# A change to a kernel

A Trainium2 kernel in raw Bass. Each change is traced through the code before it is run; then its result is given, and at the end why.

## The inputs

From the reference program:

~~~python
D_MODEL = 1024
BATCH = 1
SEQ = 1024
DEPTH = 1
GRID_W = 64
CTX_LEN = 256
HEAD_DIM = 64
N_Q_HEADS = 12
N_KV_HEADS = 4
Q_PER_KV = N_Q_HEADS // N_KV_HEADS
ATTN_WIDTH = N_Q_HEADS * HEAD_DIM
KV_WIDTH = N_KV_HEADS * HEAD_DIM
N_FOURIER_GROUPS = 4
FOURIER_GROUP_DIM = 64
FOURIER_WIDTH = N_FOURIER_GROUPS * FOURIER_GROUP_DIM
MIX_WIDTH = FOURIER_WIDTH + ATTN_WIDTH
IN_WIDTH = FOURIER_WIDTH + ATTN_WIDTH + 2 * KV_WIDTH
Q_BLOCK = 128
ROPE_BASE = 10000.0
N_EXPERTS = 16
EC_CAPACITY_FACTOR = 2
D_EXPERT = 2048
N_MOD = 6
NORM_EPS = 1e-6
kernel_name = "hymba_fnet_gqa_ec_moe_dit"
_drawn_inputs = setup_inputs
def setup_inputs(seed: int = 0) -> dict:
    key = jax.random.key(seed)
    ks = jax.random.split(key, 20)
    f32 = jnp.float32
    nrm = lambda k, shp, s: jax.random.normal(k, shp, f32) * s
    return {
        "x": nrm(ks[0], (BATCH, SEQ, D_MODEL), 1.0),
        "c": nrm(ks[1], (BATCH, D_MODEL), 1.0),
        "ctx": nrm(ks[2], (BATCH, CTX_LEN, D_MODEL), 1.0),
        "c_ctx": nrm(ks[3], (D_MODEL,), 1.0),
        "w_mod": nrm(ks[4], (DEPTH, D_MODEL, N_MOD * D_MODEL), 0.5 * D_MODEL ** -0.5),
        "b_mod": nrm(ks[5], (DEPTH, N_MOD * D_MODEL), 0.02),
        "norm_mix_g": 1.0 + nrm(ks[6], (DEPTH, D_MODEL), 0.1),
        "norm_ffn_g": 1.0 + nrm(ks[7], (DEPTH, D_MODEL), 0.1),
        "w_in": nrm(ks[8], (DEPTH, D_MODEL, IN_WIDTH), D_MODEL ** -0.5),
        "w_four": nrm(ks[9], (DEPTH, N_FOURIER_GROUPS, FOURIER_GROUP_DIM, FOURIER_GROUP_DIM), FOURIER_GROUP_DIM ** -0.5),
        "q_norm_g": 1.0 + nrm(ks[10], (DEPTH, HEAD_DIM), 0.1),
        "k_norm_g": 1.0 + nrm(ks[11], (DEPTH, HEAD_DIM), 0.1),
        "w_out": nrm(ks[12], (DEPTH, MIX_WIDTH, D_MODEL), MIX_WIDTH ** -0.5),
        "w_router": nrm(ks[13], (DEPTH, D_MODEL, N_EXPERTS), D_MODEL ** -0.5),
        "w_gate": nrm(ks[14], (DEPTH, N_EXPERTS, D_MODEL, D_EXPERT), D_MODEL ** -0.5),
        "w_up": nrm(ks[15], (DEPTH, N_EXPERTS, D_MODEL, D_EXPERT), D_MODEL ** -0.5),
        "w_down": nrm(ks[16], (DEPTH, N_EXPERTS, D_EXPERT, D_MODEL), D_EXPERT ** -0.5),
        "final_norm_g": 1.0 + nrm(ks[17], (D_MODEL,), 0.1),
    }
def setup_inputs(seed=0):
    import zlib
    import numpy as np
    out = dict(_drawn_inputs(seed))
    spreads = {}
    factors = {'ctx': 8.0,
     'c_ctx': 3.504,
     'b_mod': 4.156,
     'norm_mix_g': 4.409,
     'norm_ffn_g': 3.05,
     'q_norm_g': 8.0,
     'k_norm_g': 8.0}
    for name, (base, spread) in spreads.items():
        noise = np.random.default_rng([zlib.crc32(name.encode()), seed]).standard_normal(out[name].shape)
        drawn = base * np.exp(spread * noise) if base else spread * noise
        out[name] = __import__('jax').numpy.asarray(drawn.astype(out[name].dtype))
    for name, factor in factors.items():
        out[name] = (out[name] * factor).astype(out[name].dtype)
    return out
~~~

## The kernel

This version passes the check below. Parts that the changes do not touch are left out, as marked.

~~~python
from contextlib import ExitStack
import numpy as np
import concourse.bass as bass
from concourse import mybir
P = 128
D = 1024
N = 1024
L = 256
HD = 64
NQ, NKV = 12, 4
REP = NQ // NKV
FG, FD = 4, 64
FW = FG * FD
QW, KW = NQ * HD, NKV * HD
IN = FW + QW + 2 * KW
QK = QW + KW
NH = NQ + NKV
E = 16
DE = 2048
CAP = 2 * N // E
GRID = 64
EPS = 1e-6
ROOT = float(D) ** 0.5
KD = D // P
# ... lines 25 to 31 stand in the diff
F32 = mybir.dt.float32
F32R = mybir.dt.float32r
U32 = mybir.dt.uint32
ALU = mybir.AluOpType
ACT = mybir.ActivationFunctionType
AX = mybir.AxisListType.X
# ... lines 38 to 46 stand in the diff
    chan = np.stack([np.kron(two, np.cos(a) * scale), np.kron(two, -np.sin(a) * scale),
                     np.kron(two, np.sin(a) * scale)]).astype(np.float32)
    half = HD // 4
    freqs = (10000.0 ** (-np.arange(half, dtype=np.float32) / np.float32(half))).astype(np.float32)
    pos = np.arange(N)
    ang = [np.float32(p)[:, None] * freqs[None] for p in (pos // GRID, pos % GRID)]
    cos = np.concatenate([f(x.astype(np.float32)) for x in ang for f in (np.cos, np.cos)], 1)
    sin = np.concatenate([s * np.sin(x.astype(np.float32)) for x in ang for s in (-1, 1)], 1)
    rope = np.stack([cos, sin]).astype(np.float32)
    return {"dft": dft, "chan": chan, "rope": rope}
def expert_weights(w_gate, w_up, w_down):
    j = DE // UC
    g, u = (w.reshape(E, 2, KD // 2, P, j, UC).transpose(0, 4, 1, 3, 2, 5).reshape(E, j, 2, P, KD * UC // 2) for w in (w_gate, w_up))
    d = w_down.reshape(E, j, 2, UC // P // 2, P, D).transpose(0, 1, 2, 4, 3, 5).reshape(E, j, 2, P, UC // P // 2 * D)
    return np.stack([g, u, d], axis=2)
def build(nc, a, out):
    ctx = ExitStack()
    def dram(name, shape, dt):
        return nc.dram_tensor(name, shape, dt, kind="Internal").ap()
    def sem(name):
        return ctx.enter_context(nc.semaphore(name))
    def sb(name, shape, dt=F32, where=ctx):
        return where.enter_context(nc.sbuf_tensor(name, shape, dt))
    x_d = a["x"].rearrange("b (t p) d -> (b t) p d", p=P)
    ctx_d = a["ctx"].rearrange("b (t p) d -> (b t) p d", p=P)
    out_d = out.rearrange("b (t p) d -> (b t) p d", p=P)
    w_mod = a["w_mod"][0].rearrange("(k p) n -> p k n", p=P)
    w_in = a["w_in"][0].rearrange("(k p) n -> p k n", p=P)
    def row(v):
        return v.partition_broadcast(P)
    q_d = dram("q_scratch", [TL, P, NQ * 2 * P], F32)
    h2_d = dram("h2_scratch", [N, D], F32)
    acc_d = dram("acc_scratch", [N, D], F32)
    with ctx:
        psum = ctx.enter_context(nc.psum_tensor("banks", [P, 8, 512], F32))
        ident = sb("ident", [P, P])
        ones = sb("ones", [P, P])
        rows = sb("rows", [P, 4, D])
        G1, SH2, SC2, G2 = range(4)
        aff = sb("aff", [E, N])
        eps_c = sb("eps_c", [P, 2])
        K = ExitStack()
        ks = sb("ks", [P, NKV, KEYS], F32R, K)
        vs = sb("vs", [P, TS, NKV, 2, HD], F32R, K)
        f_tok = sb("f_tok", [P, TL, FW], F32, K)
        y_t = sb("y_t", [P, 2, N], F32, K)
        A = ExitStack()
        unit = [sb(f"unit{i}", [P, KD, UM], F32, A) for i in range(2)]
        win = sb("win", [P, KD, IN], F32, A)
        vec = sb("vec", [5 * KD, P], F32, A)
        c_sig = sb("c_sig", [P, KD, 2], F32, A)
        bg_col = sb("bg_col", [P, 3 * KD], F32, A)
        bm_col, g_col = bg_col[:, 0:2 * KD], bg_col[:, 2 * KD:3 * KD]
        mod_col = sb("mod_col", [P, 2, 2, KD], F32, A)
        xt = sb("xt", [P, D], F32, A)
        xn = sb("xn", [P, D], F32, A)
        junk = sb("junk", [P, D], mybir.dt.bfloat16, A)
        ht = [sb(f"ht{i}", [P, KD, P], F32, A) for i in range(2)]
        stat = sb("stat", [P, 4], F32, A)
        prj = sb("prj", [P, IN], F32, A)
        g_qk = sb("g_qk", [P, 2, HD], F32, A)
        rope = sb("rope", [P, 2, TL, HD], F32, A)
        sq = sb("sq", [P, QK], F32, A)
        ss = sb("ss", [P, 4, NH], F32, A)
        qkn = sb("qkn", [P, QK], F32, A)
        rot = sq
        c_wide = xt[:, :].rearrange("p (k n) -> p k n", n=P)
        hlq = sb("hlq", [P, NQ, 2, 2, HD], F32R, A)
        hlk = sb("hlk", [P, NKV, 2, HD], F32R, A)
        qst = sb("qst", [P, NQ, 2, P], F32, A)
        c_rows = qst[0:2, :, :, :].rearrange("p h a n -> p (h a n)")
        row_unit = [unit[i][:, :, :] for i in range(2)] + [win[:, :, i * UM:(i + 1) * UM] for i in range(6)]
        s = {n: sem(n) for n in (
            "ident_done", "f_done", "small_in", "tables_in", "vec_t", "silu_done", "wide_done", "c_row_done", "c_col_done", "cols_done",
            "win_in", "win_kv_in", "x_in", "ss_done", "rstd_done", "xn_done", "xT_done", "hTa", "hTb", "proj_done",
            "prj_done", "pool_qk", "ss16_done", "rstd16_done", "hl_done", "pool_v", "v_done", "qkt_done",
            "qkt_act", "qkt_dve", "q_out", "row_mm", "row_done", "unit_used", "norm_row_in",
            "mean_done", "dve_order", "pool_order", "eps_done")}
        unit_in = [sem(f"unit_in{i}") for i in range(2)]
        row_in = [sem(f"row_in{i}") for i in range(8)]
# ... lines 127 to 142 left out
        XT, PJ, QT = 0, 2, 5
# ... lines 144 to 146 left out
        with nc.Block() as block:
            @block.sync
            def _(sp):
# ... lines 150 to 193 left out
                sp.wait_ge(s["q_out"], 16 * (TL + 1))
            @block.gpsimd
            def _(pool):
# ... lines 197 to 206 left out
                def prep(n, par, kind):
                    pool.wait_ge(s["ss_done"], n + 1)
                    after(pool, s["xn_done"], n)
                    pool.tensor_tensor(stat[:, 1:2], stat[:, 0:1], eps_c[:, 1:2], ALU.add).then_inc(s["mean_done"], 1)
                    pool.wait_ge(s["mean_done"], n + 1)
                    pool.tensor_tensor(stat[:, 2:3], stat[:, 1:2], eps_c[:, 0:1], ALU.pow).then_inc(s["rstd_done"], 1)
                def norm(n, par, kind):
# ... lines 214 to 217 left out
                    pool.tensor_tensor(sq[:, c0:QK], prj[:, FW + c0:FW + QK], prj[:, FW + c0:FW + QK], ALU.mult).then_inc(s["pool_qk"], 1)
                    pool.tensor_copy(vs[:, n, :, 0, :], prj[:, FW + QK:IN].rearrange("p (h d) -> p h d", d=HD)).then_inc(s["pool_v"], 1)
                    if kind == "lat":
                        pool.tensor_copy(f_tok[:, n - TC, :], prj[:, 0:FW]).then_inc(s["f_done"], 1)
                    pool.wait_ge(s["ss16_done"], n + 1)
                    after(pool, s["hl_done"], n)
                    pool.tensor_tensor(ss[:, 1, h0:NH], ss[:, 0, h0:NH], ss[:, 3, h0:NH], ALU.add).then_inc(s["eps_done"], 1)
# ... lines 225 to 228 left out
            def _(act):
# ... lines 230 to 233 left out
                for u in range(NC_UNITS):
                    act.wait_ge(s["unit_used"], u + 1)
                    act.activation(c_rows[:, u * UM:(u + 1) * UM], psum[0:2, u % 2, 0:UM], ACT.Copy).then_inc(s["c_row_done"], 1)
# ... lines 237 to 240 left out
                def turn(n, par, kind):
# ... lines 242 to 250 left out
                def two(n, par, kind):
                    act.wait_ge(s["proj_done"], n + 1)
                    c0 = 0 if kind == "lat" else FW + QW
# ... lines 254 to 258 left out
                    act.activation(prj[:, c0:IN], pj[:, c0:IN], ACT.Copy).then_inc(s["prj_done"], 1)
                def three(n, par, kind):
                    base = (n - TC) * QTG + TC
                    if kind == "ctx":
                        act.wait_ge(s["qkt_done"], n + 1)
                        act.activation(ks[:, 0:2, bass.ds(n * P, P)],
                                       psum[:, QT, 0:2 * P].rearrange("p (h n) -> p h n", n=P), ACT.Copy).then_inc(s["qkt_act"], 4)
                        return
                    act.wait_ge(s["q_out"], (n - TC + 1) * 16)
                    for j in range(0, QTG, 2):
# ... lines 269 to 272 left out
                        act.activation(dst, src, ACT.Copy).then_inc(s["qkt_act"], 1)
                pipeline(act, ((three, -2), (turn, 1), (prep, 2), (two, 0)))
            @block.vector
            def _(dve):
# ... lines 277 to 285 left out
                for j in range(2):
                    dve.tensor_tensor(mod_col[:, 1, j, :], cols[:, 0, j, :], bg_col[:, 0:KD], ALU.add)
                    link(dve.tensor_tensor(mod_col[:, 0, j, :], cols[:, 1, j, :], bg_col[:, KD:2 * KD], ALU.add))
                    i = dve.scalar_tensor_tensor(out=mod_col[:, 0, j, :], in0=mod_col[:, 0, j, :], scalar=1.0,
                                                 in1=g_col, op0=ALU.add, op1=ALU.mult)
# ... lines 291 to 293 left out
                CH = {"lat": 5, "ctx": 2}
# ... lines 295 to 298 left out
                def turn(n, par, kind):
# ... lines 300 to 302 left out
                    for k in range(KD // 2, KD):
                        i = dve.tensor_scalar(ht[par][:, k, :], psum[:, XT + 1, (k - KD // 2) * P:(k - KD // 2 + 1) * P],
                                              mod_col[:, 0, j, k:k + 1], mod_col[:, 1, j, k:k + 1], ALU.mult, ALU.add)
                    i.then_inc(s["hTb"], 1)
                def norm(n, par, kind):
# ... lines 308 to 329 left out
                    dve.tensor_tensor(vs[:, n, :, 1, :], hv(prj[:, FW + QK:IN]), vs[:, n, :, 0, :].bitcast(F32), ALU.subtract)
                    if kind == "lat":
                        dve.tensor_tensor(hv(qkn[:, 0:QW]), hv(prj[:, FW:FW + QW]),
                                          g_qk[:, 0, :].unsqueeze(1).broadcast_to([P, NQ, HD]), ALU.mult)
                    dve.tensor_tensor(hv(qkn[:, QW:QK]), hv(prj[:, FW + QW:FW + QK]),
                                      g_qk[:, 1, :].unsqueeze(1).broadcast_to([P, NKV, HD]), ALU.mult).then_inc(s["v_done"], 1)
                    dve.wait_ge(s["pool_qk"], n + 1)
                    dve.tensor_reduce(ss[:, 0, h0:NH], hv(sq[:, c0:QK]), AX, ALU.add).then_inc(s["ss16_done"], 1)
# ... lines 338 to 341 left out
                    if kind == "lat":
# ... lines 343 to 352 left out
                        chain(dve.tensor_tensor(rot[:, :], rot[:, :], qkn[:, :], ALU.add))
# ... lines 354 to 362 left out
                    if kind == "lat":
                        dve.tensor_tensor(hlq[:, :, 1, :, :], vq, hlq[:, :, 0, :, :].bitcast(F32), ALU.subtract)
                    dve.tensor_tensor(hlk[:, :, 1, :], hv(v[:, QW:QK]), hlk[:, :, 0, :].bitcast(F32), ALU.subtract).then_inc(s["hl_done"], 1)
# ... lines 366 to 378 left out
                pipeline(dve, ((three, -2), (turn, 1), (norm, -1), (prep, 2)))
                dve.wait_ge(s["norm_row_in"], 32)
                end = first_order + TC * CH["ctx"] + TL * CH["lat"]
                order[0] = end
                for u in range(NR_UNITS):
                    r = rows[:, u * UM // D, u * UM % D:u * UM % D + UM]
                    dve.wait_ge(s["row_mm"], u + 1)
                    i = dve.tensor_tensor(r, psum[:, ROW_BANKS[u % 6], 0:UM], r, ALU.add).then_inc(s["row_done"], 1)
                dve.wait_ge(s["row_done"], NR_UNITS)
                dve.scalar_tensor_tensor(out=rows[:, SC2, :], in0=rows[:, SC2, :], scalar=1.0, in1=xn[:, :],
                                         op0=ALU.add, op1=ALU.mult).then_inc(s["row_done"], 1)
# ... lines 390 to 392 left out
            def _(pe):
# ... lines 394 to 397 left out
                for u in range(NC_UNITS):
                    pe.wait_ge(unit_in[u % 2], 16 * (u // 2 + 1))
                    if u >= 2:
                        pe.wait_ge(s["c_row_done"], u - 1)
                    for k in range(KD):
                        i = pe.matmul(psum[0:2, u % 2, 0:UM], c_sig[:, k, :], unit[u % 2][:, k, :],
                                      start=(k == 0), stop=(k == KD - 1))
                    i.then_inc(s["unit_used"], 1)
                pe.wait_ge(s["c_row_done"], NC_UNITS)
                for b in range(2 * KD):
                    i = pe.transpose(psum[:, 7, 2 * b:2 * b + 2], c_rows[:, b * P:(b + 1) * P], ident[0:2, 0:2])
                i.then_inc(s["c_col_done"], 1)
                def turn(n, par, kind):
                    pe.wait_ge(s["xn_done"], n + 1)
                    after(pe, s["hTa"], n)
                    after(pe, s["hTb"], n)
                    for k in range(KD):
                        i = pe.transpose(psum[:, XT + k // 4, (k % 4) * P:(k % 4 + 1) * P], xn[:, k * P:(k + 1) * P], ident[:, :])
                        if k % 4 == 3:
                            i.then_inc(s["xT_done"], 1)
                def two(n, par, kind):
                    pe.wait_ge(s["hTa"], n + 1)
                    pe.wait_ge(s["hTb"], n + 1)
                    if isinstance(n, int) and n in (0, TC):
                        pe.wait_ge(s["win_kv_in" if n == 0 else "win_in"], 16 if n == 0 else 32)
                    after(pe, s["prj_done"], n)
                    for c in ((1, 0, 2) if kind == "lat" else (2,)):
                        for k in range(KD):
                            i = pe.matmul(psum[:, PJ + c, :], ht[par][:, k, :], win[:, k, c * 512:(c + 1) * 512],
                                          start=(k == 0), stop=(k == KD - 1))
                    i.then_inc(s["proj_done"], 1)
                def mod_row(u):
                    if u == 0:
                        pe.wait_ge(s["wide_done"], 1)
                        pe.wait_ge(s["hTa"], TS)
                        pe.wait_ge(s["hTb"], TS)
                    if u == 3:
                        pe.wait_ge(s["prj_done"], TS)
                    pe.wait_ge(row_in[u % 8], 16 * (u // 8 + 1))
                    if u >= 6:
                        pe.wait_ge(s["row_done"], u - 5)
                    for k in range(KD):
                        i = pe.matmul(psum[:, ROW_BANKS[u % 6], 0:UM], c_wide[:, k, :], row_unit[u % 8][:, k, :],
                                      start=(k == 0), stop=(k == KD - 1))
                    i.then_inc(s["row_mm"], 1)
                def three(n, par, kind):
                    if isinstance(n, int) and n == TS - 1:
                        for u in range(EARLY):
                            mod_row(u)
                    pe.wait_ge(s["hl_done"], n + 1)
                    q32 = hlq[:, :, :, :, :].rearrange("p h a b d -> p (h a b d)").bitcast(F32)
                    k32 = hlk[:, :, :, :].rearrange("p h a d -> p (h a d)").bitcast(F32)
                    for j in range(QTG if kind == "lat" else 1):
                        if j == 0:
                            after(pe, s["qkt_act"], n * 4)
                            after(pe, s["qkt_dve"], n * 4)
                        elif j % 2 == 0:
                            pe.wait_ge(s["qkt_act"], n * 4 + j // 2)
                        elif j > 1:
                            pe.wait_ge(s["qkt_dve"], n * 4 + j // 2)
                        for b in range(4):
                            if j == 0:
                                src = k32[:, b * P:(b + 1) * P]
                            else:
                                src = q32[:, (4 * (j - 1) + b) * P:(4 * (j - 1) + b + 1) * P]
                            bank, col = (QT + b // 2, b % 2) if kind == "ctx" else (QT + j % 2, b)
                            i = pe.transpose(psum[:, bank, col * P:(col + 1) * P], src, ident[:, :])
                        i.then_inc(s["qkt_done"], 1)
                pipeline(pe, ((three, -2), (turn, 1), (two, 0)))
                for u in range(EARLY, NR_UNITS):
                    mod_row(u)
        A.close()
        nc_phase_b(nc, ctx, sem, sb, a, K, psum, ident, ones, rows, aff, eps_c, ks, vs, f_tok, y_t,
                   q_d, h2_d, acc_d, x_d)
        K.close()
        nc_phase_m(nc, ctx, sem, sb, a, psum, ident, rows, aff, eps_c, h2_d, acc_d, out_d)
def after(eng, sem_, v):
    if not (isinstance(v, int) and v <= 0):
        eng.wait_ge(sem_, v)
def nc_phase_b(nc, ctx, sem, sb, a, K, psum, ident, ones, rows, aff, eps_c, ks, vs, f_tok, y_t,
# ... lines 478 to 510 stand in the diff
            act.wait_ge(s["wf_zero"], 1)
            for g in range(FG):
                h = g % 2
                act.dma_start(wf[h * FD:(h + 1) * FD, g // 2, h * FD:(h + 1) * FD], a["w_four"][0, g]).then_inc(s["chan_in"], 16)
# ... lines 515 to 549 stand in the diff
    wrt = sb("wrt", [P, KD, E], F32, B)
    qt = sb("qt", [P, NQ, 2, P], F32R, B)
    pr = [sb(f"pr{i}", [P, KEYS], F32, B) for i in range(6)]
    pth = sb("pth", [P, 4, REP * P], F32R, B)
    ptl = sb("ptl", [P, 4, REP * P], F32R, B)
    diag = [sb(f"diag{i}", [P, REP, P], F32, B) for i in range(2)]
    rbc = sb("rbc", [P, REP * P], F32, B)
    oth = sb("oth", [P, REP * P], F32, B)
    osum = sb("osum", [P, REP * P], F32, B)
    mix = sb("mix", [P, KD, P], F32, B)
    mx = sb("mx", [P, NQ, 4], F32, B)
    nb = sb("nb", [P, NQ], F32, B)
    den = sb("den", [P, NQ, 4], F32, B)
    rden = sb("rden", [P, NQ], F32, B)
    xr = sb("xr", [P, D], F32, B)
    x2 = sb("x2", [P, D], F32, B)
    h2 = sb("h2", [P, D], F32, B)
    junk2 = sb("junk2", [P, D], F32, B)
    h2t = sb("h2t", [P, KD, P], F32, B)
    st2 = sb("st2", [P, 4], F32, B)
    lg = sb("lg", [P, 4, E], F32, B)
    s = {n: sem("b_" + n) for n in (
        "w_in", "s_done", "nb_done", "exp_done", "t_done", "hi_done", "lo_done", "pv_done", "osum_done",
        "rden_done", "diag_done", "misc_mm", "misc_free", "oth_done", "mix_done", "ymix_done", "x_in",
        "x2_done", "ss_done", "rstd_done", "mean", "h2a", "h2b", "h2_out", "x2_out", "neg_done", "lexp",
        "dve_order", "op_sum")}
    q_in = [sem(f"b_q_in{g}") for g in range(NKV)]
    CH = [(0, 512), (512, 1024), (1024, KEYS)]
    NCH = len(CH)
    NS = NCH * NQ
    KT = TS
    NT = KT * NKV
    PTB, OB, MB = 4, 6, 7
    MISC0 = 2
    def misc(t, j):
        return j if isinstance(t, int) and t == 0 else MISC0 + 10 * (t - 1) + j
    def schedule(eng_step, eng):
        eng_step(0, False, True)
        eng_step(1, True, True)
        with eng.Fori(2, TL) as t:
            eng_step(t, True, True)
        eng_step(TL, True, False)
    def use_numbers(prev, cur):
        names = []
        if prev:
            names += ["R0", "R3", "OP0", "OP1"]
        if cur:
            names += ["R6"]
        if prev:
            names += ["HT0"]
        if cur:
            names += ["R9"]
        if prev:
            names += ["HT1", "RT", "AF"]
        return {n: i for i, n in enumerate(names)}
    def flushes(prev, cur):
        return {sl: sl // 3 - 2 for sl in (0, 3, 6, 9) if (prev if sl < 6 else cur)}
    def items(i, prev, cur):
        g = i // 3 - 1
        if (g < 0 and not prev) or (g >= 0 and not cur):
            return []
        lo, hi = ((0, 4), (4, 7), (7, 10))[i % 3]
        return [KT * g + k for k in range(lo, hi)]
    def behind(t, i, prev, cur):
        if i == 0:
            return (t - 1, NQ - 1) if prev else None
        return (t, i - 1) if cur else None
    with nc.Block() as block:
        @block.sync
        def _(sp):
            def queries(t):
                src = q_d[t].rearrange("p (g n) -> p g n", g=NKV)
                for g in range(NKV):
                    src_g = src[:, g, :]
                    if not (isinstance(t, int) and t == 0):
                        sp.wait_ge(s["s_done"], NS * (t - 1) + NCH * REP * (g + 1))
                    sp.dma_start(qt[:, REP * g:REP * (g + 1), :, :].rearrange("p h a n -> p (h a n)").bitcast(F32), src_g).then_inc(q_in[g], 16)
            queries(0)
            sp.dma_start(wrt[:, :, :], a["w_router"][0].rearrange("(k p) e -> p k e", p=P)).then_inc(s["w_in"], 16)
            wo = a["w_out"][0]
            for g in range(NKV):
                half = (g % 2) * HD
                sp.dma_start(wout[half:half + HD, 3 * (g // 2):3 * (g // 2) + REP, :],
                             wo[FW + g * REP * HD:FW + (g + 1) * REP * HD, :].rearrange("(r p) n -> p r n", p=HD)).then_inc(s["w_in"], 16)
            sp.dma_start(wout[:, 6:8, :], wo[0:FW, :].rearrange("(k p) n -> p k n", p=P)).then_inc(s["w_in"], 16)
# ... lines 635 to 645 left out
            sp.wait_ge(s["x2_out"], 16 * TL)
            sp.wait_ge(s["h2_out"], 16 * TL)
        @block.gpsimd
        def _(pool):
            def step(t, prev, cur):
                use = use_numbers(prev, cur)
                fl = flushes(prev, cur)
                if prev:
                    after(pool, s["x2_done"], 2 * (t - 1))
                    pool.tensor_copy(mix[:, 6:8, :], y_t[:, :, bass.ds((t - 1) * P, P)]).then_inc(s["ymix_done"], 1)
                for i in range(NQ):
# ... lines 657 to 665 left out
                    if prev and i == 8:
                        pool.wait_ge(s["h2a"], t)
                        pool.tensor_tensor(h2[:, :], h2[:, :], rows[:, SH2, :], ALU.add).then_inc(s["h2b"], 1)
# ... lines 669 to 677 left out
                    if prev and i == 6:
                        pool.wait_ge(s["ss_done"], t)
                        pool.tensor_tensor(st2[:, 1:2], st2[:, 0:1], eps_c[:, 1:2], ALU.add).then_inc(s["mean"], 1)
# ... lines 681 to 684 left out
        def _(act):
            def step(t, prev, cur):
                use = use_numbers(prev, cur)
                fl = flushes(prev, cur)
                for i in range(NQ):
                    its = items(i, prev, cur)
                    ex = behind(t, i, prev, cur)
                    for c in range(NCH + 1):
                        if ex and c < NCH:
                            tb, h = ex
                            lo, hi = CH[c]
# ... lines 696 to 700 left out
                            act.activation(pr[(h // 3 % 2) * 3 + h % 3][:, lo:hi], psum[:, (NCH * h + c) % 4, 0:hi - lo], ACT.Exp,
                                           bias=nb[:, h:h + 1], scale=SCALE, accum_out=den[:, h, c:c + 1]).then_inc(s["exp_done"], 1)
                        if c == 0 and i in fl:
# ... lines 704 to 706 left out
                            if fl[i] % 2 == 0:
                                act.activation(oth[0:HD, :], psum[HD:P, OB, 0:REP * P], ACT.Copy).then_inc(s["oth_done"], 1)
                            else:
                                act.activation(oth[HD:P, :], psum[0:HD, OB, 0:REP * P], ACT.Copy).then_inc(s["oth_done"], 1)
                        if c < len(its):
# ... lines 712 to 716 left out
                            act.activation(pth[:, k % 4, :], psum[:, PTB + k % 2, 0:REP * P], ACT.Copy).then_inc(s["hi_done"], 1)
                        if c == 0 and i in fl:
                            act.wait_ge(s["misc_mm"], misc(t, use[f"R{i}"]) + 1)
                            after(act, s["mix_done"], G)
                            act.activation(rbc[:, :], psum[:, MB, 0:REP * P], ACT.Copy).then_inc(s["misc_free"], 1)
                    if prev and i == 8:
                        act.wait_ge(s["misc_mm"], misc(t, use["HT0"]) + 1)
                        after(act, s["neg_done"], t - 1)
                        act.activation(h2t[:, 0:4, :].rearrange("p k n -> p (k n)"), psum[:, MB, :], ACT.Copy).then_inc(s["misc_free"], 1)
                    if prev and i == 9:
                        act.wait_ge(s["misc_mm"], misc(t, use["HT1"]) + 1)
                        act.activation(h2t[:, 4:8, :].rearrange("p k n -> p (k n)"), psum[:, MB, :], ACT.Copy).then_inc(s["misc_free"], 1)
# ... lines 729 to 736 left out
                    if prev and i == 11:
                        act.wait_ge(s["misc_mm"], misc(t, use["AF"]) + 1)
                        act.activation(aff[:, bass.ds((t - 1) * P, P)], psum[0:E, MB, 0:P], ACT.Copy).then_inc(s["misc_free"], 1)
            schedule(step, act)
        @block.vector
        def _(dve):
            def step(t, prev, cur):
# ... lines 744 to 752 left out
                for i in range(NQ):
                    its = items(i, prev, cur)
                    for c in range(NCH + 1):
                        if cur and c < NCH:
                            lo, hi = CH[c]
                            dve.wait_ge(s["s_done"], NS * t + NCH * i + c + 1)
                            ins = dve.tensor_reduce(mx[:, i, c:c + 1], psum[:, (NCH * i + c) % 4, 0:hi - lo], AX, ALU.max)
# ... lines 760 to 763 left out
                        if c < len(its):
                            k = its[c]
                            dve.wait_ge(s["hi_done"], NT * t + k + 1)
                            dve.tensor_tensor(ptl[:, k % 4, :], psum[:, PTB + k % 2, 0:REP * P], pth[:, k % 4, :].bitcast(F32),
                                              ALU.subtract).then_inc(s["lo_done"], 1)
                        if c == 0 and i in fl:
# ... lines 770 to 774 left out
                            dve.tensor_tensor(osum[h, :], psum[h, OB, 0:REP * P], oth[h, :], ALU.add).then_inc(s["osum_done"], 1)
                    if i % REP == 0 and behind(t, i, prev, cur):
# ... lines 777 to 780 left out
                        ins = dve.tensor_reduce(den[:, hs, 3], den[:, hs, 0:3], AX, ALU.add)
# ... lines 782 to 786 left out
                    if prev and i in (4, 5):
# ... lines 788 to 796 left out
                        dve.tensor_tensor(x2[:, c], x2[:, c], xr[:, c], ALU.add).then_inc(s["x2_done"], 1)
# ... lines 798 to 812 left out
        def _(pe):
            def step(t, prev, cur):
# ... lines 815 to 828 left out
                for i in range(NQ):
                    its = items(i, prev, cur)
                    for c in range(NCH + 1):
                        if cur and c < NCH:
                            lo, hi = CH[c]
# ... lines 834 to 838 left out
                            o = psum[:, n % 4, 0:hi - lo]
                            pe.matmul(o, qt[:, i, 0, :], ks[:, i // 3, lo:hi], start=True, stop=False)
                            pe.matmul(o, qt[:, i, 1, :], ks[:, i // 3, lo:hi], start=False, stop=True).then_inc(s["s_done"], 1)
# ... lines 842 to 893 left out
def nc_phase_m(nc, ctx, sem, sb, a, psum, ident, rows, aff, eps_c, h2_d, acc_d, out_d):
    G1, SH2, SC2, G2 = range(4)
    M = ExitStack()
    CH = KD * UC // 2
# ... lines 898 to 903 left out
    NH2 = N // 2
# ... lines 905 to 916 left out
    x_hi, x_lo = ([sb(f"x_{n}{i}", [P, KD, P], F32R, M) for i in range(2)] for n in ("hi", "lo"))
    w_hi, w_lo = ([[sb(f"w_{n}{i}{c}", [P, CH], F32R, M) for c in range(2)] for i in range(2)] for n in ("hi", "lo"))
    sil = sb("sil", [P, UC], F32, M)
    hid = sb("hid", [P, UC], F32, M)
    h_hi, h_lo = (sb(f"h_{n}", [P, NK, P], F32R, M) for n in ("hi", "lo"))
    d_hi, d_lo = ([sb(f"d_{n}{k}", [P, D], F32R, M) for k in range(NK)] for n in ("hi", "lo"))
# ... lines 923 to 925 left out
    xa = [raw[t // 4][t // 2 % 2][:, t % 2 * D:(t % 2 + 1) * D] for t in range(TL)]
    sqj = raw[2][0][:, 0:D]
    fst = sb("fst", [P, TL, 3], F32, M)
    s = {n: sem("m_" + n) for n in (
        "top_order", "cand_zero", "cand_done", "merged", "carried", "top_done", "top_t", "cols_done", "idx_g", "x_in", "x_mm", "x_a", "x_b",
        "gate_mm", "up_mm", "sil_done", "hid_done", "ht_mm", "ht_done", "down_mm", "y_done", "y_out", "sel_done",
        "hi_done", "lo_done", "d_hi_done", "d_lo_done", "h_lo_done", "fg_in", "a_done", "mean", "rstd", "norm_done")}
    raw_in = [[sem(f"raw_in{w}{c}") for c in range(2)] for w in range(3)]
    NX = TL
    xa_in = [sem(f"xa_in{i}") for i in range(NX)]
    xa_out = [sem(f"xa_out{i}") for i in range(NX)]
    Y, HB, XB = 4, 6, 7
# ... lines 938 to 947 left out
    with nc.Block() as block:
        @block.sync
        def _(sp):
# ... lines 951 to 970 left out
            for t in range(TL):
                sp.dma_start(xa[t][:, :], acc_d.rearrange("(t p) d -> t p d", p=P)[t]).then_inc(xa_in[t], 16)
        @block.gpsimd
        def _(pool):
# ... lines 975 to 977 left out
            def carrier(n):
                pool.wait_ge(s["carried"], n + 1)
                pool.tensor_tensor(carry[:, 1:2], carry[:, 0:1], carry[:, 0:1], ALU.add).then_inc(s["carried"], 1)
# ... lines 981 to 988 left out
            def scatter(e):
# ... lines 990 to 993 left out
                pool.wait_ge(s["y_done"], e + 1)
                carrier(2 * E - 3 + e - (E - 3) if isinstance(e, int) and e > E - 3 else 2 * e + 3)
                pool.indirect_dma_start(out=acc_d, out_offset=bass.IndirectOffsetOnAxis(ap=idx_s[:, 0:1], axis=0),
                                        in_=ysc[:, :], in_offset=None, compute_op=ALU.add).then_inc(s["y_out"], 16)
# ... lines 998 to 1006 left out
            for t in range(TL):
                pool.wait_ge(s["a_done"], t + 1)
                pool.tensor_tensor(fst[:, t, 1:2], fst[:, t, 0:1], eps_c[:, 1:2], ALU.add).then_inc(s["mean"], 1)
# ... lines 1010 to 1012 left out
        def _(act):
            act.wait_ge(s["cand_zero"], 1)
            act.activation(cand[0:E, :], aff[:, 0:NH2], ACT.Copy).then_inc(s["cand_done"], 1)
            act.activation(cand[H2:EH, :], aff[:, NH2:N], ACT.Copy).then_inc(s["cand_done"], 1)
            def x_part(e, par, half):
                act.wait_ge(s["x_mm"], 2 * e + half + 1)
                after(act, s["up_mm"], 2 * NJ * (e - 1))
                bank = HB if isinstance(e, int) and e == 0 and half == 1 else XB
                act.activation(x_hi[par][:, 4 * half:4 * half + 4, :].rearrange("p k n -> p (k n)"), psum[:, bank, :], ACT.Copy).then_inc(s["x_a"], 1)
            def split(e, j, which, c):
# ... lines 1023 to 1025 left out
                act.activation(w_hi[which][c][:, :], raw[which][c][:, :], ACT.Copy).then_inc(s["hi_done"], 1)
# ... lines 1027 to 1031 left out
            def turn(e, j):
# ... lines 1033 to 1035 left out
                act.activation(h_hi[:, :, :].rearrange("p k n -> p (k n)"), psum[:, HB, :], ACT.Copy).then_inc(s["ht_done"], 1)
            def split_down(e, j):
                st = NJ * e + j
                for k in range(NK):
# ... lines 1040 to 1042 left out
                    act.activation(d_hi[k][:, :], raw[2][k // 2][:, k % 2 * D:(k % 2 + 1) * D], ACT.Copy).then_inc(s["d_hi_done"], 1)
            def expert(e, par, first, last):
                for j in range(NJ):
# ... lines 1046 to 1048 left out
                    if not (first and j == 0):
                        turn(*step_before(e, j))
# ... lines 1051 to 1062 left out
            turn(E - 1, NJ - 1)
# ... lines 1064 to 1066 left out
            for t in range(TL):
# ... lines 1068 to 1072 left out
            store(TL - 1)
# ... lines 1074 to 1076 left out
        def _(dve):
# ... lines 1078 to 1093 left out
            dve.tensor_scalar(merge[:, 2, :], b_i, float(NH2), None, ALU.add).then_inc(s["merged"], 1)
# ... lines 1095 to 1097 left out
            dve.tensor_tensor(merge[:, 3, :], a_i, merge[:, 2, :], ALU.subtract).then_inc(s["merged"], 1)
# ... lines 1099 to 1101 left out
            dve.tensor_tensor(icol[:, :], merge[:, 4, :], merge[:, 2, :], ALU.add).then_inc(s["cols_done"], 1)
            def x_part(e, par, half):
                dve.wait_ge(s["x_a"], 2 * e + half + 1)
                k = slice(4 * half, 4 * half + 4)
                bank = HB if isinstance(e, int) and e == 0 and half == 1 else XB
                dve.tensor_tensor(x_lo[par][:, k, :].rearrange("p k n -> p (k n)"), psum[:, bank, :],
                                  x_hi[par][:, k, :].bitcast(F32).rearrange("p k n -> p (k n)"), ALU.subtract).then_inc(s["x_b"], 1)
            def split(e, j, which, c):
                dve.wait_ge(s["hi_done"], 4 * (NJ * e + j) + 2 * which + c + 1)
                dve.tensor_tensor(w_lo[which][c][:, :], raw[which][c][:, :],
                                  w_hi[which][c][:, :].bitcast(F32), ALU.subtract).then_inc(s["lo_done"], 1)
            def split_down(e, j):
                st = NJ * e + j
                for k in range(NK):
                    dve.wait_ge(s["d_hi_done"], NK * st + k + 1)
                    dve.tensor_tensor(d_lo[k][:, :], raw[2][k // 2][:, k % 2 * D:(k % 2 + 1) * D], d_hi[k][:, :].bitcast(F32),
                                      ALU.subtract).then_inc(s["d_lo_done"], 1)
            def turn(e, j):
                st = NJ * e + j
                dve.wait_ge(s["ht_done"], st + 1)
                dve.tensor_tensor(h_lo[:, :, :].rearrange("p k n -> p (k n)"), psum[:, HB, :],
                                  h_hi[:, :, :].bitcast(F32).rearrange("p k n -> p (k n)"), ALU.subtract).then_inc(s["h_lo_done"], 1)
# ... lines 1124 to 1129 left out
            def result(e):
# ... lines 1131 to 1133 left out
                dve.scalar_tensor_tensor(out=ysc[:, :], in0=psum[:, Y:Y + 2, :].rearrange("p a n -> p (a n)"), scalar=gate_s[:, 0:1],
                                         in1=rows[:, G2, :], op0=ALU.mult, op1=ALU.mult).then_inc(s["y_done"], 1)
            def expert(e, par, first, last):
                for j in range(NJ):
                    if j == 1 and not first:
                        result(e - 1)
                    if not (first and j == 0):
                        split_down(*step_before(e, j))
                        turn(*step_before(e, j))
# ... lines 1143 to 1159 left out
            turn(E - 1, NJ - 1)
            result(E - 1)
            for t in range(TL):
# ... lines 1163 to 1166 left out
        def _(pe):
# ... lines 1168 to 1170 left out
            def x_turn(e, half):
# ... lines 1172 to 1176 left out
                bank = HB if isinstance(e, int) and e == 0 and half == 1 else XB
                for k in range(4):
                    i = pe.transpose(psum[:, bank, k * P:(k + 1) * P], xe[:, (4 * half + k) * P:(4 * half + k + 1) * P], ident[:, :])
                i.then_inc(s["x_mm"], 1)
            def project(e, par, j, which):
# ... lines 1182 to 1191 left out
                for k in range(KD):
                    if k % 4 == 0:
                        pe.wait_ge(s["lo_done"], 4 * st + 2 * which + k // 4 + 1)
                    hi, lo = (w[which][k // 4][:, (k % 4) * UC:(k % 4 + 1) * UC] for w in (w_hi, w_lo))
                    for x_, w_ in ((x_hi, hi), (x_hi, lo), (x_lo, hi)):
                        i = pe.matmul(psum[:, 2 * (j % 2) + which, :], x_[par][:, k, :], w_, start=(k == 0 and w_ is hi and x_ is x_hi),
# ... lines 1198 to 1200 left out
            def turn(e, j):
# ... lines 1202 to 1206 left out
                for k in range(NK):
                    i = pe.transpose(psum[:, HB, k * P:(k + 1) * P], hid[:, k * P:(k + 1) * P], ident[:, :])
                i.then_inc(s["ht_mm"], 1)
            def down(e, j):
                st = NJ * e + j
                pe.wait_ge(s["h_lo_done"], st + 1)
                if j == 0:
                    after(pe, s["y_done"], e)
# ... lines 1215 to 1222 left out
            def expert(e, par, first, last):
                for j in range(NJ):
                    project(e, par, j, 0)
                    if not (first and j == 0):
                        turn(*step_before(e, j))
# ... lines 1228 to 1235 left out
            turn(E - 1, NJ - 1)
            down(E - 1, NJ - 1)
    M.close()
def kernel(**inputs):
# ... lines 1240 to 1243 left out
    experts = expert_weights(*(np.asarray(inputs[n])[0] for n in ("w_gate", "w_up", "w_down")))
    for name, v in {**{n: inputs[n] for n in INPUTS}, "w_exp": experts, **constants()}.items():
        v = np.ascontiguousarray(v)
        arrays[f"in_{name}"] = v
        args[name] = nc.dram_tensor(f"in_{name}", v.shape, mybir.dt.from_np(v.dtype), kind="ExternalInput").ap()
    out = nc.dram_tensor("out", (1, N, D), F32, kind="ExternalOutput").ap()
    build(nc, args, out)
    return run_bass_kernel_spmd(nc, [arrays], core_ids=[0]).results[0]["out"]
~~~

## The check

Each version is built for the chip and then run in the instruction-level simulator with its race detector on. The run must end, and the outputs must be finite and agree with the reference within bounds. A version can fail by a data race, a semaphore race, a deadlock, NaN or inf, wrong values, a read of memory that it has not written, or a refusal by the build. The simulator fills memory that was never written with NaN and refuses most reads of bytes that still belong to an earlier tile.

## Change 1, to the kernel above

~~~diff
--- before.py
+++ after.py
@@ -25,7 +25,7 @@
 TL, TC = N // P, L // P
 TS = TL + TC
 KEYS = N + L
-HALF = N // 2 + 1
+HALF = N // 2
 UC = 512
 UM = 256
 SCALE = HD ** -0.5 * HD
@@ -38,9 +38,13 @@
 INPUTS = ["x", "c", "ctx", "c_ctx", "w_mod", "b_mod", "norm_mix_g", "norm_ffn_g", "w_in", "w_four",
           "q_norm_g", "k_norm_g", "w_out", "w_router", "final_norm_g"]
 def constants():
-    n, m = np.arange(N)[:, None], np.arange(HALF)[None, :]
+    n, m = np.arange(N // 2)[:, None], np.arange(N // 2)[None, :]
+    m = np.concatenate([m[:, 0::2], m[:, 1::2]], 1)
     turn = 2 * np.pi * ((n * m) % N) / N
-    dft = np.stack([np.cos(turn), np.sin(turn)]).astype(np.float32)
+    sines = np.sin(turn)
+    sines[:, 0] = 1 - 2 * (n[:, 0] % 2)
+    dft = np.stack([np.cos(turn), sines]).astype(np.float32)
+    dft = dft.reshape(2, 2, TL // 4, P, N // 2).transpose(0, 1, 3, 2, 4)
     a = 2 * np.pi * np.outer(np.arange(FD), np.arange(FD)) / FD
     scale = 1 / np.sqrt(N * FD)
     two = np.eye(P // FD)
@@ -478,33 +482,37 @@
                q_d, h2_d, acc_d, x_d):
     G1, SH2, SC2, G2 = range(4)
     F = ExitStack()
-    dft = sb("dft", [P, 2, TL, HALF + 1], F32, F)
+    TH, HB = TL // 2, HALF // 2
+    dft = sb("dft", [P, 2, TH, HALF], F32, F)
+    pm = sb("pm", [P, 2, TH, FW], F32, F)
     chan = sb("chan", [P, 3, P], F32, F)
     wf = sb("wf", [P, 2, P], F32, F)
     ab = sb("ab", [P, 2, 3, P], F32, F)
-    gt = sb("gt", [P, 2, 2, HALF + 1], F32, F)
-    s = {n: sem("f_" + n) for n in ("wf_zero", "chan_in", "ab_mm", "ab_done", "g_mm", "g_done", "y_mm", "y_done")}
+    gt = sb("gt", [P, 2, 2, HALF], F32, F)
+    mid = sb("mid", [P, 2], F32, F)
+    s = {n: sem("f_" + n) for n in ("wf_zero", "chan_in", "pm_done", "ab_mm", "ab_done", "g_mm", "g_done", "mid_done", "y_mm", "y_done")}
     dft_in = [sem(f"f_dft_in{i}") for i in range(4)]
     with nc.Block() as block:
         @block.sync
         def _(sp):
             for i in range(2):
                 for h in range(2):
-                    sp.dma_start(dft[:, i, 4 * h:4 * h + 4, 0:HALF],
-                                 a["dft"][i].rearrange("(t p) m -> p t m", p=P)[:, 4 * h:4 * h + 4, :]).then_inc(dft_in[2 * i + h], 16)
+                    sp.dma_start(dft[:, i, 2 * h:2 * h + 2, :], a["dft"][i, h]).then_inc(dft_in[2 * i + h], 16)
         @block.vector
         def _(dve):
+            for b, op in ((0, ALU.add), (1, ALU.subtract)):
+                dve.tensor_tensor(pm[:, b, :, :], f_tok[:, 0:TH, :], f_tok[:, TH:TL, :], op).then_inc(s["pm_done"], 1)
+            dve.memset(gt[:, :, 1, 0:1], 0.0)
             dve.memset(wf[:, :, :], 0.0).then_inc(s["wf_zero"], 1)
             for c in range(2):
                 dve.wait_ge(s["ab_mm"], c + 1)
                 dve.tensor_copy(ab[:, c, :, :].rearrange("p a n -> p (a n)"), psum[:, 4 + c, 0:3 * P]).then_inc(s["ab_done"], 1)
-            dve.wait_ge(s["g_mm"], 4)
-            dve.tensor_copy(gt[:, :, :, HALF - 1], psum[:, 6, 0:4].rearrange("p (c i) -> p c i", i=2)).then_inc(s["g_done"], 1)
             for c in range(2):
                 dve.wait_ge(s["y_mm"], 3 * c + 2)
-                dve.tensor_copy(y_t[:, c, N - 1:HALF - 1:-1], psum[:, 2 * c + 1, 0:HALF - 2]).then_inc(s["y_done"], 1)
-            dve.wait_ge(s["y_mm"], 6)
-            dve.tensor_copy(y_t[:, :, HALF - 1], psum[:, 7, 0:2]).then_inc(s["y_done"], 1)
+                dve.tensor_copy(y_t[:, c, N - 2:HALF:-2], psum[:, 6 + c, 1:HB])
+                dve.tensor_copy(y_t[:, c, N - 1:HALF:-2], psum[:, 6 + c, HB:HALF]).then_inc(s["y_done"], 1)
+                dve.wait_ge(s["y_mm"], 3 * c + 3)
+                dve.tensor_copy(y_t[:, c, HALF:HALF + 1], psum[:, 4 + c, 384:385]).then_inc(s["y_done"], 1)
         @block.scalar
         def _(act):
             act.dma_start(chan[:, :, :], a["chan"].rearrange("a p n -> p a n")).then_inc(s["chan_in"], 16)
@@ -515,35 +523,41 @@
             for i in range(2):
                 for c in range(2):
                     act.wait_ge(s["g_mm"], 2 * i + c + 1)
-                    act.activation(gt[:, c, i, 0:HALF - 1], psum[:, 2 * c + i, :], ACT.Copy).then_inc(s["g_done"], 1)
+                    act.activation(gt[:, c, i, i:HALF], psum[:, 2 * c + i, i:HALF], ACT.Copy).then_inc(s["g_done"], 1)
+                    if i == 1:
+                        act.activation(mid[:, c:c + 1], psum[:, 2 * c + 1, 0:1], ACT.Copy).then_inc(s["mid_done"], 1)
             for c in range(2):
                 act.wait_ge(s["y_mm"], 3 * c + 1)
-                act.activation(y_t[:, c, 0:HALF - 1], psum[:, 2 * c, :], ACT.Copy).then_inc(s["y_done"], 1)
+                act.activation(y_t[:, c, 0:HALF].rearrange("p (j b) -> p b j", b=2),
+                               psum[:, 2 * c, :].rearrange("p (b j) -> p b j", b=2), ACT.Copy).then_inc(s["y_done"], 1)
         @block.tensor
         def _(pe):
             for i in range(2):
                 for c in range(2):
-                    for t in range(TL):
-                        if c == 0 and t % 4 == 0:
-                            pe.wait_ge(dft_in[2 * i + t // 4], 16)
-                        pe.matmul(psum[:, 2 * c + i, :], f_tok[:, t, c * P:(c + 1) * P], dft[:, i, t, 0:512],
-                                  start=(t == 0), stop=(t == TL - 1))
-                    for t in range(TL):
-                        m = pe.matmul(psum[:, 6, 2 * c + i:2 * c + i + 1], f_tok[:, t, c * P:(c + 1) * P], dft[:, i, t, 512:513],
-                                      start=(t == 0), stop=(t == TL - 1))
+                    for b in range(2):
+                        if i == 0:
+                            pe.wait_ge(s["pm_done"], b + 1)
+                        for t in range(TH):
+                            if c == 0 and b == 0 and t % 2 == 0:
+                                pe.wait_ge(dft_in[2 * i + t // 2], 16)
+                            m = pe.matmul(psum[:, 2 * c + i, b * HB:(b + 1) * HB], pm[:, b, t, c * P:(c + 1) * P],
+                                          dft[:, i, t, b * HB:(b + 1) * HB], start=(t == 0), stop=(t == TH - 1))
                     m.then_inc(s["g_mm"], 1)
-            pe.wait_ge(s["chan_in"], 16 * 5)
+                if i == 0:
+                    pe.wait_ge(s["chan_in"], 16 * 5)
+                    for c in range(2):
+                        for j in range(3):
+                            m = pe.matmul(psum[:, 4 + c, j * P:(j + 1) * P], chan[:, j, :], wf[:, c, :], start=True, stop=True)
+                        m.then_inc(s["ab_mm"], 1)
+            pe.wait_ge(s["ab_done"], 2)
             for c in range(2):
-                for j in range(3):
-                    i = pe.matmul(psum[:, 4 + c, j * P:(j + 1) * P], chan[:, j, :], wf[:, c, :], start=True, stop=True)
-                i.then_inc(s["ab_mm"], 1)
-            pe.wait_ge(s["ab_done"], 2)
-            pe.wait_ge(s["g_done"], 5)
-            for c in range(2):
-                for (bank, lo, hi, b) in ((2 * c, 0, 512, 1), (2 * c + 1, 1, 512, 2), (7, 512, 513, 1)):
-                    o = psum[:, bank, 0:hi - lo] if bank < 7 else psum[:, 7, c:c + 1]
-                    pe.matmul(o, ab[:, c, 0, :], gt[:, c, 0, lo:hi], start=True, stop=False)
-                    pe.matmul(o, ab[:, c, b, :], gt[:, c, 1, lo:hi], start=False, stop=True).then_inc(s["y_mm"], 1)
+                pe.wait_ge(s["g_done"], 3 + c)
+                pe.matmul(psum[:, 2 * c, :], ab[:, c, 0, :], gt[:, c, 0, :], start=True, stop=False)
+                pe.matmul(psum[:, 2 * c, :], ab[:, c, 1, :], gt[:, c, 1, :], start=False, stop=True).then_inc(s["y_mm"], 1)
+                pe.matmul(psum[:, 6 + c, 1:HALF], ab[:, c, 0, :], gt[:, c, 0, 1:HALF], start=True, stop=False)
+                pe.matmul(psum[:, 6 + c, 1:HALF], ab[:, c, 2, :], gt[:, c, 1, 1:HALF], start=False, stop=True).then_inc(s["y_mm"], 1)
+                pe.wait_ge(s["mid_done"], c + 1)
+                pe.matmul(psum[:, 4 + c, 384:385], ab[:, c, 0, :], mid[:, c:c + 1], start=True, stop=True).then_inc(s["y_mm"], 1)
     F.close()
     B = ExitStack()
     wout = sb("wout", [P, KD, D], F32, B)
~~~

### Trace

1. The diff in order.
   - `HALF` goes from 513 to 512.
   - `constants()`: 512 rows of n; 512 columns of m, evens then odds; sine column 0 replaced; layout becomes [2, 2, P, 2, 512].
   - Allocations: `dft` shrinks; `pm` and `mid` are new; `gt` loses two columns; semaphores `pm_done` and `mid_done` are new.
   - Sync: four DMAs into `dft`.
   - Vector: two sums into `pm`, a memset of `gt` column 0, new mirror copies from banks 6 and 7, one column from banks 4 and 5. The wait `g_mm` 4 and the copies from the old banks 6 and 7 go.
   - Scalar: `gt` from column i, `mid`, interleaving `y_t` write.
   - Tensor: folded first transform into banks 0 to 3, `ab` in the middle, three output products per c.

2. Constants. Is the fold right? Adding 512 to n multiplies both the cosine and the sine of 2πnm/1024 by (-1)^m. Even m therefore needs f[n]+f[n+512] and odd m the difference. `pm[:, 0]` is the sum and meets columns 0:256, the evens; `pm[:, 1]` meets 256:512. Sine column 0 becomes `1 - 2 * (n[:, 0] % 2)`, which is cos(πn), the m=512 column. It is even and lies in half b=0, so it uses the sum, correctly since 512 is even. The integers n and m are not reused by the printed lines after it; `chan` and `rope` use their own.

3. Layout. `reshape(2, 2, 2, 128, 512).transpose(0, 1, 3, 2, 4)` gives [i, h, p, t', m] with n = (2h+t')·128 + p. `a["dft"][i, h]` is [128, 2, 512] and the destination `dft[:, i, 2 * h:2 * h + 2, :]` matches. For t = 0..3, `f_tok[:, t]` pairs with `f_tok[:, t+4]`, which is 512 tokens later. The shapes agree, and `np.ascontiguousarray` removes the transposed strides.

4. Space. `dft` drops from 2·8·514·4 = 32896 bytes to 2·4·512·4 = 16384; `pm` adds 8192 and `mid` 8; `gt` drops by 32 bytes. The net is smaller.

5. First transform on the tensor engine. For i=0, c=0, b=0 the waits are `pm_done` 1, then `dft_in[0]` at t=0 and `dft_in[1]` at t=2. For b=1 it is `pm_done` 2. For i=1, c=0, b=0 it is `dft_in[2]` and `dft_in[3]`. The c=1 trips follow on the same queue. `pm` is written by two vector instructions, each with its own increment, and its source `f_tok` was finished in the earlier block.
   Does the b=1 `start` damage b=0, both being in bank 2c+i? The Trainium skill's page on PSUM says that the first matmul of a group clears bits over the whole bank but not data. The b=0 group has had all four matmuls by then, and b=1 uses other columns. The sums stay. `g_mm` rises once per (i, c), to 4.

6. `ab`. After i=0 the tensor engine waits for `chan_in` 80, which is one `chan` transfer plus four `w_four` transfers. The scalar queue issues these after `wf_zero` 1, before its first `g_mm` wait. `wf_zero` comes after the vector sums and memsets, none of which waits on the tensor engine. No cycle there. The products go to banks 4 and 5, columns 0:384; `ab_mm` c+1 releases the copy of bank 4 while bank 5 is written.

7. Scalar evacuation. With `g_mm` 1 it reads bank 0 while bank 2 is filled; with 2, bank 2; with 3, bank 1, into `gt[:, 0, 1, 1:512]` and `mid[:, 0:1]`, while bank 3 is filled; with 4, bank 3. So `g_done` is 1, 2, 3, 4 and `mid_done` 1, 2. All increments of `g_done` now come from one engine, so values 3 and 4 have one meaning each.

8. Column 0 of the sine part. Does anything order `dve.memset(gt[:, :, 1, 0:1], 0.0)`, which has no increment, with the matmul reading `gt[:, c, 1, :]`? The later vector instructions carry `wf_zero` and `ab_done`, and the tensor engine waits for `ab_done` 2. The vector queue is strict FIFO by the PSUM page, and the copies behind `ab_done` start only after `ab_mm`, a trip through the tensor engine that itself needs `wf_zero`. The zero is there. The scalar engine writes only columns 1:512, so the writers are disjoint.

9. Output products. For c=0: `g_done` 3 means `gt[:, 0]` is complete and bank 0 was read at `g_done` 1. Bank 0 is rewritten while the scalar engine may still read bank 3, a different bank. Next comes bank 6, columns 1:512, `y_mm` 2; then `mid_done` 1 and bank 4 column 384, `y_mm` 3. Bank 4 was last read by the copy under `ab_done`, already awaited. For c=1: `g_done` 4, banks 2, 7 and 5, `y_mm` 4, 5, 6. Bank 2 was read at `g_done` 2.
   Concurrent readers: scalar on bank 0 after `y_mm` 1 and bank 2 after 4; vector on bank 6 after 2, bank 4 after 3, bank 7 after 5, bank 5 after 6. None is a bank the tensor engine is then writing, and the two readers never share a bank.

10. Indices of `y_t`. The scalar write views 0:512 as (j, b) and the source as (b, j): position 2j+b receives column 256b+j, which is m=2j+b. Evens of the mirror: `N - 2:HALF:-2` is 1022 down to 514, 255 places, against `1:256`, 255 columns, where column j holds m=2j and goes to 1024-2j. Odds: 1023 down to 513, 256 places, against 256:512. The single column goes to 512. All 1024 places are written once, and bank 6 column 0, never written, is never read. Is the sign right? The forward product uses `ab` 1 (minus sine) and the mirror `ab` 2 (plus sine), matching an odd sine transform; m=512 has no sine term.

11. Legality. `pm` inputs both span 128 partitions from partition 0, so they share a start quadrant. No output exceeds one bank, all PSUM accesses are fp32, and the rearranged operands step only along the free dimension. The pool engine touches no PSUM in this hunk.

12. Riskiest access: the unincremented memset of `gt` column 0 read by the tensor engine; `pe.wait_ge(s["ab_done"], 2)` closes it. Left-out lines could use `HALF`, but no printed line does outside this phase. The arithmetic, bank and wait traces close, so a pass is forecast.

Verdict before the run: it passes the check (chance of passing: 90 in 100).

### Result

The version passed the check. It also gave the right result on a Trainium2 chip.

## Why change 1 passed

A near version failed with a data race:

~~~text
PsumBankConflict: PSUM bank conflict (core 0): Activation READ(banks) and the earlier DVE READ(banks) both use PSUM bank 1, partitions 0-31, and nothing orders them: the earlier instruction is DVE instruction #225 and engine Activation is only synchronized with DVE instructions through #222.
Prior Instruction I-1921 : DVE TensorCopy wait:S[f_g_mm]>=3 out=[dt.float32@mid_set:[[2, 128], [1, 1]]] in=[dt.float32@banks_set+512:[[4096, 128], [1, 1]]]  update:S[f_mid_done]++1
[cut]
~~~

From that version to this one:

~~~diff
--- before.py
+++ after.py
@@ -509,7 +509,4 @@
                 dve.tensor_copy(ab[:, c, :, :].rearrange("p a n -> p (a n)"), psum[:, 4 + c, 0:3 * P]).then_inc(s["ab_done"], 1)
             for c in range(2):
-                dve.wait_ge(s["g_mm"], 3 + c)
-                dve.tensor_copy(mid[:, c:c + 1], psum[:, 2 * c + 1, 0:1]).then_inc(s["mid_done"], 1)
-            for c in range(2):
                 dve.wait_ge(s["y_mm"], 3 * c + 2)
                 dve.tensor_copy(y_t[:, c, N - 2:HALF:-2], psum[:, 6 + c, 1:HB])
@@ -528,4 +525,6 @@
                     act.wait_ge(s["g_mm"], 2 * i + c + 1)
                     act.activation(gt[:, c, i, i:HALF], psum[:, 2 * c + i, i:HALF], ACT.Copy).then_inc(s["g_done"], 1)
+                    if i == 1:
+                        act.activation(mid[:, c:c + 1], psum[:, 2 * c + 1, 0:1], ACT.Copy).then_inc(s["mid_done"], 1)
             for c in range(2):
                 act.wait_ge(s["y_mm"], 3 * c + 1)
~~~

The place most easily broken is bank 1, and likewise bank 3, after the sine matmuls. Two copies leave that bank: column 0 into `mid`, and the rest into `gt` by `act.activation(gt[:, c, i, i:HALF], psum[:, 2 * c + i, i:HALF], ACT.Copy)`.

In the near version the vector engine did the `mid` copy behind `dve.wait_ge(s["g_mm"], 3 + c)`. The scalar engine waits for the same value, `2 * i + c + 1` = 3 at i=1, c=0. Both are released together, and neither waits for the other. The message names the DVE `TensorCopy` I-1921 with `S[f_g_mm]>=3`, reading bank 1. The part shown does not print the Activation; the only scalar read of bank 1 in this block is the `gt` copy at i=1, c=0.

The rule is in the message, and the Trainium skill's page on PSUM agrees: two engines may not use one bank and quadrant at once. Reads against reads count, and disjoint columns do not help.

Here `act.activation(mid[:, c:c + 1], psum[:, 2 * c + 1, 0:1], ACT.Copy)` follows the `gt` copy on the same engine, so one engine reads the bank. The tensor engine takes `mid` only after `mid_done`, and bank 1 is not written again in this block.

The trace in hindsight. One detail of step 6 is false: the `chan` transfer is issued before `act.wait_ge(s["wf_zero"], 1)`, and only the four `w_four` transfers come after it; nothing hangs on this, since `chan` does not need the zeroed `wf`. The other steps hold. Step 7 decided it, since it places both reads of banks 1 and 3 on the scalar queue. It never asked whether the `mid` read and the `gt` read could collide, so the closest risk was closed only in passing. Step 9 checked shared banks for the output readers only, and step 12 named the `gt` memset as riskiest instead. The recounts hold: 32896 and 16384 bytes, 255 and 256 mirror places, `g_mm` to 4, `y_mm` to 6. The pass settles for the check, and the chip result for the output, the doubt in step 12 about left-out uses of `HALF`.

To carry over. When a change adds a second small copy out of a PSUM bank, check whether another engine evacuates that bank behind the same semaphore value; disjoint columns and read-only use do not make the pair safe.
